# A change to a kernel

A Trainium2 kernel in Tile. Each change is traced through the code before it is run; then its result is given, and at the end why.

## The inputs

From the reference program:

~~~python
D_MODEL = 1024
BATCH = 1
SEQ = 1024
DEPTH = 2
GRID_W = 64
CTX_LEN = 256
HEAD_DIM = 64
GLA_HEADS = 4
GLA_DK = 32
GLA_DV = 64
GLA_QK = GLA_HEADS * GLA_DK
GLA_V = GLA_HEADS * GLA_DV
GLA_GATE_RANK = 16
GLA_GATE_TAU = 16.0
GLA_CHUNK = 64
GMLP_GROUPS = 4
GMLP_GDIM = 64
GMLP_WIDTH = GMLP_GROUPS * GMLP_GDIM
GMLP_CHUNK = 128
SWA_HEADS = 8
SWA_KV_HEADS = 2
SWA_REP = SWA_HEADS // SWA_KV_HEADS
SWA_Q = SWA_HEADS * HEAD_DIM
SWA_KV = SWA_KV_HEADS * HEAD_DIM
SWA_WINDOW = 128
ROPE_AXIS_DIM = HEAD_DIM // 2
ROPE_THETA = 10000.0
MIX_WIDTH = GLA_V + GMLP_WIDTH + SWA_Q
IN_SPLITS = (GLA_QK, GLA_QK, GLA_V, GLA_V, 2 * GLA_GATE_RANK, 2 * GMLP_WIDTH, SWA_Q, SWA_KV, SWA_KV)
IN_COLS = 2 * GLA_QK + 2 * GLA_V + 2 * GLA_GATE_RANK + 2 * GMLP_WIDTH + SWA_Q + 2 * SWA_KV
D_FF = -(-8 * D_MODEL // (3 * 256)) * 256
kernel_name = 'hybrid_dit_gla_gmlp_swa'
_first_inputs = setup_inputs
_narrow_inputs = setup_inputs
~~~

The reference program's inputs, by name, type and shape:

~~~text
x: float32 [1, 1024, 1024]
c: float32 [1, 1024]
ctx: float32 [1, 256, 1024]
c_ctx: float32 [1024]
mod_w: float32 [2, 1024, 6144]
mod_b: float32 [2, 6144]
n1_pre: float32 [2, 1024]
n1_post: float32 [2, 1024]
n2_pre: float32 [2, 1024]
n2_post: float32 [2, 1024]
w_in: float32 [2, 1024, 2080]
w_out: float32 [2, 1024, 1024]
gla_wa2: float32 [2, 2, 16, 128]
gla_ba: float32 [2, 2, 128]
gla_norm: float32 [2, 64]
gmlp_ln_g: float32 [2, 256]
gmlp_ln_b: float32 [2, 256]
gmlp_ws: float32 [2, 4, 128, 128]
gmlp_bs: float32 [2, 4, 128]
gmlp_out_g: float32 [2, 256]
swa_sink: float32 [2, 8]
swa_out_g: float32 [2, 512]
ffn_w_gu: float32 [2, 1024, 5632]
ffn_w_down: float32 [2, 2816, 1024]
~~~

## The kernel

This version passes the check below. Parts that the changes do not touch are left out, as marked.

~~~python
import itertools
import numpy as np
import concourse.bass as bass
from concourse import mybir
F32 = mybir.dt.float32
F32R = mybir.dt.float32r
U8 = mybir.dt.uint8
I32 = mybir.dt.int32
AF = mybir.ActivationFunctionType
ALU = mybir.AluOpType
AX = mybir.AxisListType
PSUM = bass.MemoryType.PSUM
D = 1024
DEPTH = 2
P = 128
KC = 8
FF = 2816
NFC = FF // P
# ... lines 19 to 26 stand in the diff
HALVES = ((0, 5), (5, 10))
MX = {"c": 0, "l": 1}
def constants():
    c = {}
    c["ident"] = np.eye(P, dtype=np.float32)
    r = np.arange(64)
    fr = np.concatenate([r, r])
    isf = np.arange(P) < 64
# ... lines 35 to 84 left out
    nxt = np.where(j <= q, 0.0, BIG).astype(np.float32)
    z = np.zeros((P, P), np.float32)
    c["swm"] = np.concatenate([prev, z, nxt, z, z, prev, z], axis=1)
    inv = np.power(np.float32(10000.0), -np.arange(0, 32, 2, dtype=np.float32) / np.float32(32))
    tok = np.arange(1024)
    pos = np.stack([(tok // 64), (tok % 64)]).astype(np.float32)
    d = np.arange(P) % 64
    ang = pos[d // 32] * inv[d % 16][:, None]
# ... lines 93 to 98 stand in the diff
    live = [[0, total, gen] for total, gen in streams]
    while live:
        live.sort(key=lambda x: x[0] / x[1])
# ... lines 102 to 109 left out
class Net:
# ... lines 111 to 113 left out
        self.mode, self.mode_load, self.mode_insts = None, None, []
        self.sums = []
# ... lines 116 to 118 left out
    def t(self, pool, tag, shape, dt=F32, bufs=None):
        kw = {} if bufs is None else {"bufs": bufs}
        return pool.tile(list(shape), dt, tag=tag, name=self.nm(tag), **kw)
    def b2(self):
        return self.t(self.ps, "b2", [P, 1024], bufs=2)
    def b1(self):
        return self.t(self.ps, "b1", [P, 512], bufs=4)
    def act(self, out, in_, func, **kw):
        nc, tc = self.nc, self.tc
        mode = {AF.Exp: "natural_log_exp_and_others", AF.Ln: "natural_log_exp_and_others",
                AF.Gelu: "gelu_and_others", AF.Silu: "silu_and_others"}[func]
        if mode != self.mode:
            ld = nc.scalar.preload_act_table_set(mode)
            for p in self.mode_insts:
                self.order(ld, p)
            self.mode, self.mode_load, self.mode_insts = mode, ld, []
        r = nc.scalar.activation(out, in_, func, **kw)
        self.order(r, self.mode_load)
        self.mode_insts.append(r)
        return r
    def order(self, later, earlier):
        self.tc.add_manual_dep(later.ins, earlier.ins.name,
                               mybir.DependencyInfo(mybir.DependencyClass.NoSync, mybir.DependencyReason.DATA))
# ... lines 142 to 153 stand in the diff
        nc.vector.tensor_sub(l[:, :width], sv, h[:, :width].bitcast(F32))
        return h, l
    def cols(self, w, l, k0, k1, c0, c1):
        return w[l, k0 * P : k1 * P, c0:c1].rearrange("(k p) n -> p k n", p=P)
    def mm3(self, out, ah, al, bh, bl, first, last):
        mm = self.nc.tensor.matmul
        mm(out, ah, bh, start=first, stop=False)
        mm(out, ah, bl, start=False, stop=False)
        mm(out, al, bh, start=False, stop=last)
    def rstd(self, ss, n, scale, eps, out=None):
        nc, pl = self.nc, self.small
        v = self.t(pl, "rs_v", [P, 8], bufs=4)[:, :n]
        y = self.t(pl, "rs_y", [P, 8], bufs=4)[:, :n]
        b = self.t(pl, "rs_b", [P, 8], bufs=4)[:, :n]
        o = self.t(pl, "rs_o", [P, 8], bufs=8)[:, :n] if out is None else out
        nc.vector.tensor_scalar(v, ss, scale, eps, op0=ALU.mult, op1=ALU.add)
        nc.vector.tensor_scalar(y.bitcast(I32), v.bitcast(I32), -0.5, 1597463007.0, op0=ALU.mult, op1=ALU.add)
        for s_ in range(3):
            if n == 1:
                nc.vector.scalar_tensor_tensor(b, y, y, v, op0=ALU.mult, op1=ALU.mult)
            else:
                nc.vector.tensor_mul(b, y, y)
                nc.vector.tensor_mul(b, b, v)
            nc.vector.tensor_scalar(b, b, -0.5, 1.5, op0=ALU.mult, op1=ALU.add)
            nc.vector.tensor_mul(o if s_ == 2 else y, y, b)
        return o
    def sumsq(self, src, junk, tag="ssq"):
        s = self.t(self.small, tag, [P, 1], bufs=6)
        self.nc.scalar.activation(junk, src, AF.Square, accum_out=s)
        return s
    def first_stats(self, i):
        xt = self.t(self.fix, "xt", [P, D], bufs=2)
        self.nc.sync.dma_start(xt, self.x_src(0, i))
        jk = self.t(self.fix, "ht", [P, D], bufs=2)
        self.nc.scalar.activation(jk, xt, AF.Square, accum_out=self.ss[0][:, i : i + 1])
    def mod_setup(self):
# ... lines 190 to 199 left out
        self.c4 = self.t(self.const, "c4", [P, KC, 4], F32R)
        self.c4z = self.t(self.const, "c4z", [P, KC, 4])
        nc.vector.memset(self.c4z, 0.0)
        for m in range(2):
            h, l = self.c4[:, :, 2 * m], self.c4[:, :, 2 * m + 1]
# ... lines 205 to 214 stand in the diff
            yield from self.mod_piece(way, l, j, split)
        self.mod_rest()
    def mod_rest(self):
        if self.late:
            self.late()
        self.late = None
    def mod_piece(self, way, l, j, split):
        nc, a = self.nc, self.a
# ... lines 223 to 235 stand in the diff
        todo = [(n, k) for n in range(2) for k in range(KC)]
        ready = []
        def load():
            if todo:
                n, k = todo.pop(0)
                st = next(spare[0]) if way == "both" else self.t(pool, "ms", [P, 512], bufs=staged)
                nc.sync.dma_start(st, a["mod_w"][l, k * P : (k + 1) * P, j * D + n * 512 : j * D + (n + 1) * 512])
                ready.append(st)
        def finish(n, sums):
# ... lines 245 to 276 stand in the diff
        for n in range(2):
            if way == "pe":
                ps = self.b1()
            elif way == "both":
# ... lines 281 to 284 left out
            for k in range(KC):
# ... lines 286 to 290 left out
                if way == "pe":
                    parts = [(self.c4z, st)]
                    if k in split:
# ... lines 294 to 296 left out
                        parts = [(self.c4, h), (self.c4, lo)]
# ... lines 298 to 300 left out
                for m in range(2):
# ... lines 302 to 309 left out
                    else:
                        nc.vector.scalar_tensor_tensor(x, st, c, x, op0=ALU.mult, op1=ALU.add)
            self.mod_rest()
            self.late = lambda n=n, sums=ps if way == "pe" else acc: finish(n, sums)
    def gates(self, l, j, pool, need_ctx):
        out = []
        for m in range(2 if need_ctx else 1):
            g = self.t(pool, f"gate{m}", [P, D], bufs=1)
# ... lines 318 to 327 stand in the diff
        for k in range(KC):
            nc.tensor.transpose(ps[:, k * P : (k + 1) * P], xt[:, k * P : (k + 1) * P], self.ident)
        return ps.rearrange("p (k t) -> p k t", k=KC)
    def modulate(self, src, slot, m, sc, sh):
        nc = self.nc
        hh, hl = self.H
        h = self.t(self.fix, "ht", [P, D], bufs=2).rearrange("p (k t) -> p k t", k=KC)
        for k in range(KC):
# ... lines 336 to 386 left out
    def load(self, upto):
# ... lines 388 to 391 left out
        while len(self.have) < min(upto, len(pieces)):
            k0, k1, cs = pieces[len(self.have)]
            kk, nn = k1 - k0, sum(c[1] - c[0] for c in cs)
            st = self.t(self.wp, "ws", [P, D], bufs=2)
            sv = st[:, : kk * nn].rearrange("p (k n) -> p k n", k=kk)
# ... lines 397 to 412 left out
    def project(self, l, half, w, st, uv, nxt, freed=None, spare=()):
        nc, a = self.nc, self.a
        need_ctx = l < self.layers - 1
        t0, t1 = half
        n = (t1 - t0) * P
        hh, hl = self.H
# ... lines 419 to 421 left out
        def fm(c0, rng):
# ... lines 423 to 425 left out
            parts = 2 if m > 512 else 1
            sz = m // parts
            out = []
            for p_ in range(parts):
                o = ps[:, p_ * 512 : p_ * 512 + sz]
                s = slice(rng[0] + p_ * sz, rng[0] + (p_ + 1) * sz)
                for k in range(KC):
                    ks = slice(k * P, (k + 1) * P)
# ... lines 434 to 437 left out
        def tm(nn, tiles):
            parts = []
# ... lines 440 to 443 left out
            for i in tiles:
                ps = self.b1()
                s = slice((i - t0) * P, (i - t0 + 1) * P)
                for k in range(KC):
                    self.mm3(ps[:, :nn], hh[:, k, s], hl[:, k, s], parts[k][0], parts[k][1], k == 0, k == KC - 1)
                yield i, ps
        alltiles = range(t0, t1)
        ltiles = alltiles if need_ctx else range(max(t0, CT), t1)
        nl = len(ltiles)
# ... lines 453 to 459 stand in the diff
        for hf in range(2):
            for i, ps in tm(256, ltiles):
                nc.scalar.copy(uv[:, i - t0, hf * 256 : hf * 256 + 256], ps[:, :256])
                yield 2.6
        self.act(uv[:, j0 : j0 + nl, :], uv[:, j0 : j0 + nl, :], AF.Gelu)
        ag = self.t(self.small, "bna", [P, 5, 2], bufs=2)
        for i in ltiles:
            bs_ = self.t(self.small, "bns", [P, 6], bufs=2)
            nc.vector.bn_stats(bs_, uv[:, i - t0, 256:512])
            nc.vector.bn_aggr(ag[:, i - t0, :], bs_)
        r = self.rstd(ag[:, j0 : j0 + nl, 1], nl, 1.0, 1e-5)
        for i in ltiles:
            v = uv[:, i - t0, 256:512]
            nc.vector.tensor_scalar(v, v, ag[:, i - t0, 0:1], r[:, i - t0 - j0 : i - t0 - j0 + 1], op0=ALU.subtract, op1=ALU.mult)
            nc.vector.tensor_mul(v, v, self.lng)
            nc.vector.tensor_add(v, v, self.lnb)
        for _ in spare:
# ... lines 477 to 502 stand in the diff
        rsin = self.t(w, "rsin", [P, 640], bufs=1)
        nc.sync.dma_start(rcos[:, :rn], a["rcos"][:, r0 : r0 + rn])
        nc.sync.dma_start(rsin[:, :rn], a["rsin"][:, r0 : r0 + rn])
        def rope(o, s, scale, dst):
            ht = self.t(self.fix, "ht", [P, D], bufs=2)
            raw = ht[:, 0:384]
            m = s.stop - s.start
            nc.scalar.mul(raw[:, :m], o, scale)
# ... lines 511 to 517 left out
            p0 = g0 + l0 - CT * P - r0
# ... lines 519 to 525 left out
        for o, s in (yield from fm(1824, full)):
            rope(o, s, 1.0, kr[:, s])
            gs = slice(t0 * P + s.start, t0 * P + s.stop)
            for g in range(2):
                src = kr[g * 64 : g * 64 + 64, s]
                same = st["kh"][g][g * 64 : g * 64 + 64, gs]
                for d in (same, st["kh"][g][64 - g * 64 : 128 - g * 64, gs]):
# ... lines 533 to 538 stand in the diff
        for c in range(4):
            for o, s in (yield from fm(1312 + c * P, lat)):
                rope(o, s, -0.125, st["sq"][:, c, t0 * P + s.start : t0 * P + s.stop])
            if c == 0:
                ps = self.b2()
                for i in alltiles:
                    nc.tensor.transpose(ps[:, (i - t0) * P : (i - t0 + 1) * P], vr[:, (i - t0) * P : (i - t0 + 1) * P], self.ident)
                pv = ps[:, :n].rearrange("p (t g d) -> p t g d", g=2, d=64)
                sv = st["sv"][:, t0:t1]
                nc.scalar.copy(sv[:, :, :, 0, :], pv)
                nc.vector.tensor_sub(sv[:, :, :, 1, :], pv, sv[:, :, :, 0, :].bitcast(F32))
# ... lines 550 to 553 left out
        for i, ps in tm(256, ltiles):
# ... lines 555 to 561 left out
            nc.vector.tensor_mul(g3, g3, self.gnorm.unsqueeze(1).to_broadcast([P, 4, 64]))
            nc.sync.dma_start(self.gsp[i], ge)
            yield 2.6
            if nxt:
                nxt[i - t0]()
                yield 1.0
# ... lines 568 to 574 stand in the diff
        z = ps[:, P : 3 * P]
        for b in range(2):
            nc.tensor.matmul(z[:, b * P : (b + 1) * P], ct[:, b, :], st["wa2"], start=True, stop=True)
        e = st["lg"][:, i, :]
# ... lines 579 to 582 left out
    def gla_local(self, l, i, w, st, full):
        nc = self.nc
        mm = nc.tensor.matmul
# ... lines 586 to 594 left out
        n_ = 0
# ... lines 596 to 620 left out
        ep = self.t(w, "ep", [P, 1024], bufs=1)
        for b in range(2):
            pp = self.b1()
            for n_, x in enumerate((lh, ll)):
                mm(pp, x[:, b, :], self.gdp, start=(n_ == 0), stop=(n_ == 1))
            self.act(ep[:, b * 512 : (b + 1) * 512], pp, AF.Exp, scale=1.0 / 16)
        qk = self.t(w, "qk", [P, 1024], bufs=1)
        sh4 = [P, 16, 8, 8]
        nc.gpsimd.tensor_mul(qk.rearrange("p (b s t) -> p b s t", s=8, t=8),
                             q.rearrange("p (b t) -> p b t", t=8).unsqueeze(2).to_broadcast(sh4),
                             k.rearrange("p (b s) -> p b s", s=8).unsqueeze(3).to_broadcast(sh4))
        nc.vector.tensor_mul(qk, qk, ep)
        yield 0.9
        el = self.t(w, "el", [P, 1024], bufs=1)
        for b in range(2):
            pl = self.b1()
            for n_, x in enumerate((lh, ll)):
                mm(pl, x[:, b, :], self.gdl[:, b, :], start=(n_ == 0), stop=(n_ == 1))
# ... lines 639 to 647 stand in the diff
        yield 0.9
        pcmp = self.b1()
        qv = qk.rearrange("p (x t) -> p x t", t=8)
        for j in range(8):
            mm(pcmp[:, j * 4 : j * 4 + 4], qv[:, :, j], self.hsel, start=True, stop=True)
        att = self.t(w, "att", [P, 4, P], bufs=2)
        nc.vector.tensor_mul(att.rearrange("p h (b t) -> p h b t", t=8),
# ... lines 655 to 672 stand in the diff
        nc.vector.tensor_mul(k, q, ei[:, 1, :])
        nc.vector.tensor_mul(q, q, ei[:, 0, :])
        nc.scalar.copy(v, po[:, :256])
        yield 0.9
    def gla_scan(self, st):
        st["before"] = [{}, {}]
        for d, order in ((0, list(range(TT))), (1, [1, 0] + list(range(TT - 1, CT - 1, -1)))):
            s = None
            for j, i in zip(order, order[1:]):
                o = st["ds"][:, j, d * 64 : d * 64 + 64]
                if s is not None:
                    self.nc.vector.scalar_tensor_tensor(o, s, st["dec"][:, j, d : d + 1], o, op0=ALU.mult, op1=ALU.add)
                s = st["before"][d][i] = o
    def gla_final(self, pair, w, st):
        nc = self.nc
        ss = self.t(self.small, "oss", [P, 2, 4], bufs=2)
        for n, i in enumerate(pair):
            bd = self.t(w, f"lv{i % 2}", [P, 4, P], bufs=2).rearrange("p h (d e) -> p h d e", d=2)
# ... lines 691 to 700 stand in the diff
            sq = self.t(w, "osq", [P, 256], bufs=1)
            nc.scalar.activation(sq, o, AF.Square)
            nc.vector.tensor_reduce(ss[:, n, :], sq.rearrange("p (h e) -> p h e", h=4), axis=AX.X, op=ALU.add)
            yield 0.9
        r = self.rstd(ss.rearrange("p n h -> p (n h)"), 8, 1.0 / 64, 1e-6)
        for n, i in enumerate(pair):
# ... lines 707 to 713 left out
    def gla_stream(self, l, w, st, need_ctx):
        def tiles(par):
            for i in range(par, TT, 2):
                yield from self.gla_local(l, i, w, st, need_ctx or i >= CT)
        a, b = tiles(0), tiles(1)
        for _ in range(4):
            yield next(a)
        live = [b, a]
        while live:
            for g in list(live):
                try:
                    yield next(g)
                except StopIteration:
                    live.remove(g)
        self.gla_scan(st)
        yield 0.1
        for i in range(0 if need_ctx else CT, TT, 2):
            yield from self.gla_final((i, i + 1), w, st)
    def swa_stream(self, l, w, st, blocks):
        nc = self.nc
        blk = {}
        def begin(i):
            qs = self.t(w, "qs", [P, 8, P], F32R, bufs=2)
            qe = qs.rearrange("p (c o) t -> p c o t", o=2)
            src = st["sq"][:, :, i * P : (i + 1) * P]
            for o in range(2):
                a, b = slice(64 * o, 64 * o + 64), slice(64 - 64 * o, 128 - 64 * o)
                nc.scalar.copy(qe[a, :, o, :], src[a])
                nc.gpsimd.tensor_sub(qe[b, :, o, :], src[a], qe[a, :, o, :].bitcast(F32))
            if i < CT:
                tiles, mask = [0, 1], None
            elif i < TT - 1:
                tiles = [j for j in (i - 1, i, i + 1) if j >= CT] + [0, 1]
                mask = self.swm[:, (5 - len(tiles)) * P : 640]
            else:
                tiles = [0, 1, i - 1, i]
                mask = self.swm[:, 384:896]
            s = lambda n: self.t(self.small, n, [P, 8], bufs=3)
            blk[i] = dict(qs=qs, tiles=tiles, mask=mask, W=len(tiles) * P, mn=s("mn"), ls=s("ls"), p={}, pt={},
                          co=self.t(w, "co", [P, 512], bufs=CO))
# ... lines 754 to 772 left out
        def turn(i, h):
# ... lines 774 to 776 left out
            n = len(b["tiles"])
# ... lines 778 to 782 left out
            pv = pt[:, : n * P].rearrange("p (j q) -> p j q", q=P)
# ... lines 784 to 789 left out
            n = len(b["tiles"])
            for j, kt in enumerate(b["tiles"]):
# ... lines 792 to 796 left out
        def back(i, hp):
            b = blk[i]
            po, ot = b["po"], b["ot"]
            for h2 in range(2):
                nc.tensor.transpose(po[:, 256 + h2 * P : 256 + (h2 + 1) * P], ot[:, h2 * P : (h2 + 1) * P], self.ident)
            pv = po[:, 256:].rearrange("p (h x d) -> p h x d", h=2, x=2)
            co = b["co"][:, hp * P : (hp + 1) * P].rearrange("p (h d) -> p h d", h=2)
            nc.scalar.copy(co, pv[:, :, 0, :])
            nc.vector.tensor_add(co, co, pv[:, :, 1, :])
# ... lines 806 to 811 stand in the diff
            nc.vector.tensor_sub(es, b["mn"], self.sink)
            self.act(es, es, AF.Exp)
            nc.vector.tensor_add(ls, ls, es)
            nc.vector.reciprocal(ls, ls)
            c3 = co.rearrange("p (h e) -> p h e", h=8)
            nc.vector.tensor_mul(c3, c3, ls.unsqueeze(2).to_broadcast([P, 8, 64]))
# ... lines 818 to 824 stand in the diff
        for u in range(len(units) + B):
            if u < len(units):
                scores(*units[u])
                if u % 8 == 4 and u + 4 < len(units):
                    begin(units[u + 4][0])
# ... lines 830 to 866 left out
    def post(self, pool, i, y, gates, src, dst, ss, final):
        nc = self.nc
        xt = self.t(pool, "xp", [P, D], bufs=1)
# ... lines 870 to 880 left out
        if ss is not None:
            self.sums.append((y, ss[:, i : i + 1]))
    def stats_of_sums(self):
        for y, s in self.sums:
            self.nc.scalar.activation(self.t(self.fix, "ht", [P, D], bufs=2), y, AF.Square, accum_out=s)
        self.sums.clear()
    def open_hp(self):
        self.n += 1
# ... lines 889 to 894 stand in the diff
    def layer(self, l):
        nc, tc, a = self.nc, self.tc, self.a
        need_ctx = l < self.layers - 1
        tp = lambda n, side: tc.tile_pool(name=f"{n}{l}", bufs=1, reuse_waits="tile", side=side)
        with tp("ss", "left") as sp_:
# ... lines 900 to 906 stand in the diff
            with tp("pj", "left") as pj:
                uv = self.t(sp_, "uv", [P, 5, 512], bufs=1)
                self.proj_consts(l, pj)
                st["wa2"], st["ct"] = self.gate_consts(l, sp_)
                spare = ()
                def proj():
                    nxt = self.normed(2 * l, lambda i: self.x_src(l, i), range(5, TT), l, 0)
# ... lines 914 to 919 left out
                streams = [(300.0, proj())]
                if l == 0:
                    sq, lg = st["sq"][:, :, 640:1152], st["lg"][:, 5:, :].rearrange("p t n -> p (t n)")
                    self.mring = ([lg[:, 0:512], lg[:, 512:1024]], [[sq[:, m, :], sq[:, m + 2, :]] for m in range(2)], [st["q"][:, 640:1152]]), 2
                    spare = self.mod_stream("both", [(0, j) for j in (2, 3, 4)])
                    streams += [(20.0, stats()), (MP, spare)]
                merge(*streams)
            self.close_hp()
            with tp("sw", "left") as sp, tp("ga", "right") as gp:
                self.gla_consts(l, gp)
# ... lines 930 to 936 stand in the diff
            streams = [(420.0 * (2 if need_ctx else 1.6), self.ffn(l, fp, need_ctx))]
            if l + 1 < self.layers:
                streams.append((MF, self.mod_stream("dve", [(0, 5)] + [(l + 1, j) for j in (1, 0, 2, 3, 4, 5)])))
                self.mring = fp, 2
            merge(*streams)
    def ffn(self, l, fp, need_ctx):
        nc, a = self.nc, self.a
        halves = [list(range(*x)) for x in (HALVES if need_ctx else ((CT, 6), (6, TT)))]
        G = 4
        hh, hl = self.H
        WO, WG, WD = a["w_out"], a["ffn_w_gu"], a["ffn_w_down"]
# ... lines 948 to 954 stand in the diff
        def cats(tiles):
            return [lambda slot=slot, i=i: cat_tile(slot, i) for slot, i in enumerate(tiles)]
        queue = [c for _ in halves for c in range(NFC)]
        ready = []
        def ahead():
# ... lines 960 to 972 stand in the diff
        for hi, tiles in enumerate(halves):
            done = lambda ti, i: self.post(fp, i, yas[ti], gates, self.x_src(l, i), self.x1[l][i], self.ss[2 * l + 1], False)
            yield from self.down_group([hh[:, k, :] for k in range(4)], [hl[:, k, :] for k in range(4)], w0, tiles, yas, True, None, None)
            if hi == 0:
                w0 = [self.split(row(WO, k), D) for k in range(4)]
            else:
                ahead()
            yield from self.down_group([hh[:, k, :] for k in range(4, 8)], [hl[:, k, :] for k in range(4, 8)], w1, tiles, yas, False, done,
                                       cats(halves[1]) if hi == 0 else norm2[0])
            if hi == 0:
                w1 = [self.split(row(WO, k), D, **seconds) for k in range(4, 8)]
        groups = [range(0, NFC % G)] + [range(c, c + G) for c in range(NFC % G, NFC, G)]
        final = l == self.layers - 1
# ... lines 986 to 1015 stand in the diff
                    nxt = norm2[hi + 1]
                elif last and not final:
                    nxt = self.normed(2 * l + 2, lambda i: self.x_src(l + 1, i), range(5), l + 1, 0)
                    self.plan(l + 1)
                if last and hi == 0:
                    gates = self.gates(l, 5, fp, need_ctx)
                done = lambda ti, i: self.post(fp, i, yas[ti], gates, self.x1[l][i], self.x_dst(l, i),
# ... lines 1023 to 1037 left out
        self.gog = self.bcast(pj, "gog", a["gmlp_out_g"][l], 256)
        self.gbs = self.t(pj, "gbs", [P, 4])
        nc.sync.dma_start(self.gbs, a["gmlp_bs"][l].rearrange("g p -> p g"))
        self.wsT = None
    def spatial_weights(self, l, pj):
        nc, a = self.nc, self.a
        ws = self.t(self.fix, "xt", [P, D], bufs=2)[:, :512].rearrange("p (g q) -> p g q", g=4)
        nc.sync.dma_start(ws, a["gmlp_ws"][l].rearrange("g p q -> p g q"))
        self.wsT = self.t(pj, "wsT", [P, 4, P])
        ps = self.b1()
        for g in range(4):
            nc.tensor.transpose(ps[:, g * P : (g + 1) * P], ws[:, g, :], self.ident)
# ... lines 1050 to 1059 stand in the diff
        nc, a = self.nc, self.a
        t = self.t(pool, "uv", [P, 5, 512], F32R, bufs=1)
        self.gdp, self.gdl, self.gdi = t[:, 0, :], t[:, 1:3, :], t[:, 3:5, :]
# ... lines 1063 to 1078 left out
    def swa_consts(self, l, sp):
        nc, a = self.nc, self.a
        self.swg = self.t(sp, "swg", [P, 512])
        for tag, n, dt, bufs in (("co", 512, F32, CO), ("ot", 256, F32, 2), ("pth", 1280, F32R, 2), ("ptl", 1280, F32R, 2),
                                 ("pe", 640, F32, 4), ("qs", 1024, F32R, 2)):
# ... lines 1084 to 1086 left out
        nc.sync.dma_start(self.swg, a["swa_out_g"][l].unsqueeze(0).to_broadcast([P, 512]))
    def run(self):
        nc, tc, a = self.nc, self.tc, self.a
        with tc.tile_pool(name="const", bufs=1) as self.const, tc.tile_pool(name="fix", bufs=1) as self.fix, \
             tc.tile_pool(name="small", bufs=2) as self.small, \
             tc.tile_pool(name="ps", bufs=1, space=PSUM) as self.ps:
            self.ident = self.t(self.const, "ident", [P, P])
# ... lines 1094 to 1099 stand in the diff
            self.gsp = [tc.dram_tile([P, 256], F32, name=f"gsp{i}") for i in range(TT)]
            self.x1 = [[tc.dram_tile([P, D], F32, name=f"x1_{l}_{i}") for i in range(TT)] for l in range(self.layers)]
            self.xs = [None] + [[tc.dram_tile([P, D], F32, name=f"xs_{l}_{i}") for i in range(TT)] for l in range(1, self.layers)]
            self.gdr = {(l, j): tc.dram_tile([2, D], F32, name=f"gate_{l}_{j}") for l in range(self.layers) for j in (2, 5)}
            self.ss = [self.t(self.const, f"ss{x}", [P, TT]) for x in range(2 * self.layers)]
            self.mods = {}
            self.open_hp()
            with tc.tile_pool(name="boot", bufs=1, reuse_waits="tile") as bp:
                self.mring = bp, 12
                self.mod_setup()
                x = self.first(5, bp)
# ... lines 1111 to 1116 stand in the diff
            for l in range(self.layers):
                self.layer(l)
            self.close_hp()
_INS = ["x", "c", "ctx", "c_ctx", "mod_w", "mod_b", "n1_pre", "n1_post", "n2_pre", "n2_post", "w_in", "w_out",
# ... lines 1121 to 1135 left out
~~~

## The check

Each version is built for the chip and then run in the instruction-level simulator with its race detector on. The run must end, and the outputs must be finite and agree with the reference within bounds. A version can fail by a data race, a semaphore race, a deadlock, NaN or inf, wrong values, a read of memory that it has not written, or a refusal by the build. The simulator fills memory that was never written with NaN and refuses most reads of bytes that still belong to an earlier tile. Tile gives a tile its slot at its first write; tiles of one tag take their slots in the order in which the code first writes them, while other ready work may be reordered; a deadlock over slots is found when the kernel is built.

## Change 1, to the kernel above

~~~diff
--- before.py
+++ after.py
@@ -19,8 +19,10 @@
 TT = 10
 CT = 2
 BIG = 1.0e30
-GS, MP, MF = 125.0, 80.0, 112.0
+GS, MP, MF = (125.0, 125.0), 75.0, 105.0
 LATE = 3
+HPO = 400
+WPO = (("wl", F32R, 4), ("wh", F32R, 4), ("ws", F32, 2))
 SPL = (0, 2, 4, 6)
 CO = 2
 TVB = 3, 5, 6
@@ -93,6 +95,7 @@
     sgn = np.where((d % 32) < 16, -1.0, 1.0).astype(np.float32)
     c["rcos"] = np.cos(ang).astype(np.float32)
     c["rsin"] = (np.sin(ang) * sgn[:, None]).astype(np.float32)
+    c["fold"] = np.tile(np.eye(32, dtype=np.float32), (4, 1))
     c["sel"] = (np.arange(4)[:, None] // 2 == np.arange(2)[None, :]).astype(np.float32)
     return c
 def merge(*streams):
@@ -142,12 +145,12 @@
     def tap(self, name, src):
         if name in self.dbg:
             self.nc.gpsimd.dma_start(self.dbg[name], src)
-    def split(self, src, width, tags=("wh", "wl"), bufs=4, pool=None):
+    def split(self, src, width, tags=("wh", "wl"), bufs=4, pool=None, queue=None):
         nc = self.nc
         pool = pool or self.wp
         st = self.t(self.wp, "ws", [P, D], bufs=2)
         sv = st[:, :width]
-        nc.sync.dma_start(sv if len(src.shape) == 2 else sv.rearrange("p (k n) -> p k n", k=src.shape[1]), src)
+        (queue or nc.sync).dma_start(sv if len(src.shape) == 2 else sv.rearrange("p (k n) -> p k n", k=src.shape[1]), src)
         h = self.t(pool, tags[0], [P, D], F32R, bufs=bufs)
         l = self.t(pool, tags[1], [P, D], F32R, bufs=bufs)
         nc.scalar.copy(h[:, :width], sv)
@@ -205,10 +208,6 @@
             nc.scalar.copy(h, s[:, m, :])
             nc.vector.tensor_sub(l, s[:, m, :], h.bitcast(F32))
             nc.vector.tensor_copy(self.c4z[:, :, 2 * m], s[:, m, :])
-        self.one = self.t(self.const, "one", [P, 2, 2])
-        nc.vector.memset(self.one, 0.0)
-        for m in range(2):
-            nc.vector.memset(self.one[:, m, m : m + 1], 1.0)
     def mod_stream(self, way, pieces, split=()):
         self.late = None
         for l, j in pieces:
@@ -223,13 +222,14 @@
         gain = {1: "n1_pre", 4: "n2_pre", 2: "n1_post", 5: "n2_post"}.get(j)
         gate = j in (2, 5)
         col = lambda v: v.rearrange("(k p) -> p k", p=P)
-        if not gate:
-            o = self.t(self.const, f"mod{l}{j}", [P, KC, 2], bufs=1)
-            bc = self.t(self.small, "biascol", [P, KC], bufs=2)
-            nc.sync.dma_start(bc, col(a["mod_b"][l, j * D : (j + 1) * D]))
-            if gain:
-                g = self.t(self.small, "gaincol", [P, KC], bufs=2)
-                nc.sync.dma_start(g, col(a[gain][l]))
+        om = self.t(self.const, "gate" if gate else f"mod{l}{j}", [P, 2, KC], bufs=1)
+        o = om.rearrange("p m k -> p k m")
+        bc = self.t(self.small, "biascol", [P, KC], bufs=2)
+        nc.sync.dma_start(bc, col(a["mod_b"][l, j * D : (j + 1) * D]))
+        if gain:
+            g = self.t(self.small, "gaincol", [P, KC], bufs=2)
+            nc.sync.dma_start(g, col(a[gain][l]))
+        sums32 = self.t(self.small, "modr", [P, 64], bufs=1)
         pool, staged = self.mring
         if way == "both":
             spare = [itertools.cycle(x) for x in pool]
@@ -245,32 +245,38 @@
             if way == "pe":
                 rows = self.t(self.fix, "ht", [P, D], bufs=2)[0:4, :512]
                 nc.scalar.copy(rows, sums[0:4, :])
+                ps = self.b1()[:, :8].rearrange("p (k m) -> p k m", m=2)
+                for k in range(4):
+                    nc.tensor.matmul(ps[:, k, :], rows[:, k * P : (k + 1) * P], self.sel, start=True, stop=True)
+                write(slice(4 * n, 4 * n + 4), ps)
+                return
+            turned = self.t(self.fix, "ht", [P, D], bufs=2)
+            for m in range(2):
+                nc.vector.transpose(turned[:, m * 512 : (m + 1) * 512], sums[m])
+            nc.vector.tensor_reduce(sums32[:, 32 * n : 32 * n + 32], turned.rearrange("p (x r) -> p x r", r=32), axis=AX.X, op=ALU.add)
+            if n == 0:
+                return
             ps = self.b1()
+            x = sums32.rearrange("p (x b) -> p b x", b=4)
+            for b in range(4):
+                nc.tensor.matmul(ps[32 * b : 32 * b + 32, :16], self.fold, x[:, b, :], start=True, stop=True)
+            pv = ps[:, :16].rearrange("p (n m k) -> p n k m", n=2, m=2)
+            for n_ in range(2):
+                write(slice(4 * n_, 4 * n_ + 4), pv[:, n_])
             if gate:
-                if way == "pe":
-                    nc.tensor.matmul(ps[0:2, :], self.sel, rows, start=True, stop=True)
-                for m in range(2 if way != "pe" else 0):
-                    nc.tensor.matmul(ps[0:2, :], self.one[:, m, :], sums[m], start=(m == 0), stop=(m == 1))
-                gr = self.t(self.fix, "ht", [P, D], bufs=2)[0:2, :].rearrange("p (x n) -> p x n", x=2)
-                nc.sync.dma_start(gr[:, 0, :], a["mod_b"][l, j * D + n * 512 : j * D + (n + 1) * 512].unsqueeze(0).to_broadcast([2, 512]))
-                nc.sync.dma_start(gr[:, 1, :], a[gain][l, n * 512 : (n + 1) * 512].unsqueeze(0).to_broadcast([2, 512]))
-                nc.vector.tensor_add(gr[:, 0, :], gr[:, 0, :], ps[0:2, :])
-                nc.vector.tensor_mul(gr[:, 0, :], gr[:, 0, :], gr[:, 1, :])
-                nc.sync.dma_start(self.gdr[l, j][:, n * 512 : (n + 1) * 512], gr[:, 0, :])
-                return
-            for k in range(4):
-                ks = slice(k * P, (k + 1) * P)
-                if way == "pe":
-                    nc.tensor.matmul(ps[:, 2 * k : 2 * k + 2], rows[:, ks], self.sel, start=True, stop=True)
-                else:
-                    for m in range(2):
-                        nc.tensor.matmul(ps[:, 2 * k + m : 2 * k + m + 1], sums[m][:, ks], self.one[:, 0, 0:1], start=True, stop=True)
-            ov = o[:, 4 * n : 4 * n + 4, :]
-            wide = lambda v: v[:, 4 * n : 4 * n + 4].unsqueeze(2).to_broadcast([P, 4, 2])
-            nc.vector.tensor_add(ov, ps[:, :8].rearrange("p (k m) -> p k m", m=2), wide(bc))
-            if gain:
+                nc.tensor.transpose(ps[0:16, P : 2 * P], om.rearrange("p m k -> p (m k)"), self.ident)
+                rows = self.t(self.fix, "ht", [P, D], bufs=2)[0:16, :P]
+                nc.scalar.copy(rows, ps[0:16, P : 2 * P])
+                nc.sync.dma_start(self.gdr[l, j].rearrange("m (k p) -> (m k) p", p=P), rows)
+        def write(ks, ps):
+            ov = o[:, ks, :]
+            wide = lambda v: v[:, ks].unsqueeze(2).to_broadcast([P, 4, 2])
+            nc.vector.tensor_add(ov, ps, wide(bc))
+            if gate:
+                nc.vector.tensor_mul(ov, ov, wide(g))
+            elif gain:
                 nc.vector.scalar_tensor_tensor(ov, ov, 1.0, wide(g), op0=ALU.add, op1=ALU.mult)
-            if n == 1:
+            if ks.stop == KC:
                 self.mods[l, j] = o
         for _ in range(staged - 1):
             load()
@@ -318,10 +324,10 @@
             self.nc.sync.dma_start(g, self.gdr[l, j][m : m + 1, :].to_broadcast([P, D]))
             out.append(g)
         return out
-    def turned(self, src, r):
+    def turned(self, src, r, queue=None):
         nc = self.nc
         xt = self.t(self.fix, "xt", [P, D], bufs=2)
-        nc.sync.dma_start(xt, src)
+        (queue or nc.sync).dma_start(xt, src)
         if r is not None:
             nc.vector.tensor_scalar_mul(xt, xt, r)
         ps = self.b2()
@@ -453,7 +459,7 @@
         j0 = ltiles[0] - t0
         for i, ps in tm(288, alltiles):
             nc.scalar.copy(st["v"][:, i, :], ps[:, :256])
-            nc.scalar.copy(st["code"][:, i, :], ps[:, 256:288])
+            nc.scalar.copy(st["code"][:, i % 5, :], ps[:, 256:288])
             yield 2.8
         for o, s in (yield from fm(128, full)):
             nc.scalar.copy(st["k"][:, t0 * P + s.start : t0 * P + s.stop], o)
@@ -477,26 +483,6 @@
             pass
         for o, s in (yield from fm(0, lat)):
             nc.scalar.mul(st["q"][:, t0 * P + s.start : t0 * P + s.stop], o, 32.0 ** -0.5)
-        if self.wsT is None:
-            self.spatial_weights(l, w)
-        for g in range(4):
-            ps = self.b1()
-            vs = uv[:, j0 : j0 + nl, 256 + g * 64 : 320 + g * 64]
-            us = uv[:, j0 : j0 + nl, g * 64 : g * 64 + 64]
-            pv = ps[:, : nl * 64].rearrange("p (t c) -> p t c", c=64)
-            nc.tensor.matmul(pv, self.wsT[:, g, :], vs, start=True, stop=True)
-            nc.vector.scalar_tensor_tensor(us, pv, self.gbs[:, g : g + 1], us, op0=ALU.add, op1=ALU.mult)
-        yield 2.2
-        ss = self.t(self.small, "gss", [P, 5], bufs=2)
-        for i in ltiles:
-            nc.scalar.activation(uv[:, i - t0, 256:512], uv[:, i - t0, 0:256], AF.Square, accum_out=ss[:, i - t0 : i - t0 + 1])
-        r = self.rstd(ss[:, j0 : j0 + nl], nl, 1.0 / 256, 1e-6)
-        for i in ltiles:
-            u = uv[:, i - t0, 0:256]
-            nc.vector.scalar_tensor_tensor(u, u, r[:, i - t0 - j0 : i - t0 - j0 + 1], self.gog, op0=ALU.mult, op1=ALU.mult)
-            nc.sync.dma_start(self.cat[i][:, 256:512], u)
-        if freed:
-            freed()
         r0 = max(0, t0 - CT) * P
         rn = (t1 - CT) * P - r0
         rcos = self.t(w, "rcos", [P, 640], bufs=1)
@@ -533,6 +519,26 @@
                     nc.scalar.copy(d, src)
                 for d in (st["kl"][g][0:64, gs], st["kl"][g][64:128, gs]):
                     nc.vector.tensor_sub(d, src, same.bitcast(F32))
+        if self.wsT is None:
+            self.spatial_weights(l, w)
+        for g in range(4):
+            ps = self.b1()
+            vs = uv[:, j0 : j0 + nl, 256 + g * 64 : 320 + g * 64]
+            us = uv[:, j0 : j0 + nl, g * 64 : g * 64 + 64]
+            pv = ps[:, : nl * 64].rearrange("p (t c) -> p t c", c=64)
+            nc.tensor.matmul(pv, self.wsT[:, g, :], vs, start=True, stop=True)
+            nc.vector.scalar_tensor_tensor(us, pv, self.gbs[:, g : g + 1], us, op0=ALU.add, op1=ALU.mult)
+        yield 2.2
+        ss = self.t(self.small, "gss", [P, 5], bufs=2)
+        for i in ltiles:
+            nc.scalar.activation(uv[:, i - t0, 256:512], uv[:, i - t0, 0:256], AF.Square, accum_out=ss[:, i - t0 : i - t0 + 1])
+        r = self.rstd(ss[:, j0 : j0 + nl], nl, 1.0 / 256, 1e-6)
+        for i in ltiles:
+            u = uv[:, i - t0, 0:256]
+            nc.vector.scalar_tensor_tensor(u, u, r[:, i - t0 - j0 : i - t0 - j0 + 1], self.gog, op0=ALU.mult, op1=ALU.mult)
+            nc.sync.dma_start(self.cat[i][:, 256:512], u)
+        if freed:
+            freed()
         vr = self.t(w, "kr", [P, 640], bufs=1)
         for o, s in (yield from fm(1952, full)):
             nc.scalar.copy(vr[:, s], o)
@@ -568,7 +574,7 @@
     def log_gates(self, i, st):
         nc = self.nc
         ps = self.b1()
-        nc.tensor.transpose(ps[0:32, 0:P], st["code"][:, i, :], self.ident)
+        nc.tensor.transpose(ps[0:32, 0:P], st["code"][:, i % 5, :], self.ident)
         ct = st["ct"][i % 2]
         for d in range(2):
             nc.scalar.copy(ct[32 * d : 32 * d + 32, :, 64 * d : 64 * d + 64], ps[0:32, 0:P].rearrange("p (b t) -> p b t", b=2))
@@ -639,9 +645,10 @@
             self.act(el[:, b * 512 : (b + 1) * 512], pl, AF.Exp, scale=1.0 / 16)
         e5 = el.rearrange("p (b x l t) -> p x l b t", b=2, x=2, l=4)
         qkl = []
+        LVE = nc.vector, nc.vector
         for n_, src in enumerate((q, k)):
             o = self.t(w, f"lv{n_}", [P, 4, P], bufs=2)
-            nc.vector.tensor_mul(o.rearrange("p l (b t) -> p l b t", b=2), e5[:, n_],
+            LVE[n_].tensor_mul(o.rearrange("p l (b t) -> p l b t", b=2), e5[:, n_],
                                  src.rearrange("p (b t) -> p b t", b=2).unsqueeze(1).to_broadcast([P, 4, 2, 64]))
             qkl.append(o)
         ql, kl = qkl
@@ -655,18 +662,19 @@
                              pcmp[:, :32].rearrange("p (j h) -> p h j", h=4).unsqueeze(2).to_broadcast([P, 4, 16, 8]),
                              self.gm8.rearrange("p (b t) -> p b t", t=8).unsqueeze(1).to_broadcast([P, 4, 16, 8]))
         yield 1.7
-        for h in range(4):
-            pa = self.b1()
-            hs = slice(32 * h, 32 * h + 32)
-            mm(pa[:, 0:P], kl[hs, 1, :], ql[hs, 1, :], start=True, stop=True)
-            for lv, n in ((2, 32), (3, 64)):
-                for s0 in range(0, P, n):
-                    t0 = s0 ^ n
-                    mm(pa[s0 : s0 + n, t0 : t0 + n], kl[hs, lv, s0 : s0 + n], ql[hs, lv, t0 : t0 + n], start=True, stop=True)
-            mm(pa[:, P : 2 * P], kl[hs, 0, :], ql[hs, 0, :], start=True, stop=True)
+        for h0 in (0, 2):
+            pa = self.b1().rearrange("p (x h t) -> p x h t", x=2, h=2)
+            for h in range(2):
+                hs = slice(32 * (h0 + h), 32 * (h0 + h) + 32)
+                mm(pa[:, 0, h, :], kl[hs, 1, :], ql[hs, 1, :], start=True, stop=True)
+                for lv, n in ((2, 32), (3, 64)):
+                    for s0 in range(0, P, n):
+                        t0 = s0 ^ n
+                        mm(pa[s0 : s0 + n, 0, h, t0 : t0 + n], kl[hs, lv, s0 : s0 + n], ql[hs, lv, t0 : t0 + n], start=True, stop=True)
+                mm(pa[:, 1, h, :], kl[hs, 0, :], ql[hs, 0, :], start=True, stop=True)
+                yield 0.9
             for n_ in range(2):
-                nc.vector.copy_predicated(att[:, h, :], self.gml[:, n_ * P : (n_ + 1) * P], pa[:, n_ * P : (n_ + 1) * P])
-            yield 0.9
+                nc.vector.copy_predicated(att[:, h0 : h0 + 2, :], self.gml[:, n_, :, :], pa[:, n_])
         po = self.b1()
         for h in range(4):
             mm(po[:, h * 64 : h * 64 + 64], att[:, h, :], v[:, h * 64 : h * 64 + 64], start=True, stop=True)
@@ -691,10 +699,11 @@
             ps = self.b1()
             tk = slice(i * P, (i + 1) * P)
             pv = ps[:, :256].rearrange("p (h e) -> p h e", h=4)
+            BDE = nc.gpsimd
             terms = [(d, x[:, tk]) for d, x in enumerate((st["q"], st["k"])) if i in st["before"][d]]
             for x_, (d, q) in enumerate(terms):
-                for h in range(4):
-                    nc.scalar.mul(bd[:, h, d, :], st["before"][d][i], self.hsel[:, h : h + 1])
+                BDE.tensor_mul(bd[:, :, d, :], st["before"][d][i].unsqueeze(1).to_broadcast([P, 4, 64]),
+                               self.hsel.unsqueeze(2).to_broadcast([P, 4, 64]))
                 nc.tensor.matmul(pv, q, bd[:, :, d, :], start=(x_ == 0), stop=(x_ == len(terms) - 1))
             o = st["v"][:, i, :]
             nc.vector.tensor_add(o, o, ps[:, :256])
@@ -806,6 +815,7 @@
             if hp == 3:
                 finish(i)
         def finish(i):
+            QF = nc.gpsimd if i == blocks[-1] else nc.sync
             b = blk.pop(i)
             ls, co = b["ls"], b["co"]
             es = self.t(self.small, "es", [P, 8], bufs=2)
@@ -818,7 +828,7 @@
             c2 = self.t(self.fix, "ht", [P, D], bufs=2)[:, :512]
             r = self.rstd(self.sumsq(co, c2), 1, 1.0 / 512, 1e-6)
             nc.vector.scalar_tensor_tensor(co, co, r, self.swg, op0=ALU.mult, op1=ALU.mult)
-            nc.sync.dma_start(self.cat[i][:, 512:1024], co)
+            QF.dma_start(self.cat[i][:, 512:1024], co)
         units = [(i, h) for i in blocks for h in range(8)]
         begin(blocks[0])
         T, V, B = TVB
@@ -889,6 +899,8 @@
         self.hp_cm = [self.tc.tile_pool(name=f"{x}{self.n}", bufs=1, reuse_waits="tile", side="right") for x in ("hp", "wp")]
         hp, self.wp = [x.__enter__() for x in self.hp_cm]
         self.H = [self.t(hp, x, [P, KC, 640], F32R) for x in ("hh", "hl")]
+        for tag, dt, bufs in WPO:
+            self.t(self.wp, tag, [P, D], dt, bufs=bufs)
     def close_hp(self):
         for x in self.hp_cm[::-1]:
             x.__exit__(None, None, None)
@@ -900,7 +912,7 @@
             st = {
                 "kh": [self.t(sp_, f"kh{g}", [P, TT * P], F32R) for g in range(2)],
                 "kl": [self.t(sp_, f"kl{g}", [P, TT * P], F32R) for g in range(2)],
-                "code": self.t(sp_, "code", [P, TT, 32]), "lg": self.t(sp_, "lg", [P, TT, 256]), "v": self.t(sp_, "v", [P, TT, 256]),
+                "code": self.t(sp_, "code", [P, 5, 32]), "lg": self.t(sp_, "lg", [P, TT, 256]), "v": self.t(sp_, "v", [P, TT, 256]),
                 "q": self.t(sp_, "q", [P, TT * P]), "k": self.t(sp_, "k", [P, TT * P]),
                 "sv": self.t(sp_, "sv", [P, TT, 2, 2, 64], F32R), "sq": self.t(sp_, "sq", [P, 4, TT * P]),
             }
@@ -930,7 +942,7 @@
                 self.swa_consts(l, sp)
                 st.update({"ds": self.t(gp, "ds", [P, TT, P]), "dec": self.t(gp, "dec", [P, TT, 2])})
                 blocks = list(range(0 if need_ctx else CT, TT))
-                streams = [(GS, self.gla_stream(l, gp, st, need_ctx)), ((len(blocks) * 8 + 4) * 1.8, self.swa_stream(l, sp, st, blocks))]
+                streams = [(GS[l], self.gla_stream(l, gp, st, need_ctx)), ((len(blocks) * 8 + 4) * 1.8, self.swa_stream(l, sp, st, blocks))]
                 merge(*streams)
         self.open_hp()
         with tp("ff", "left") as fp:
@@ -948,7 +960,7 @@
         row = lambda w, k: w[l, k * P : (k + 1) * P, :]
         seconds = dict(tags=("dh", "dl"), pool=fp)
         def cat_tile(slot, i):
-            pv = self.turned(self.cat[i], None)
+            pv = self.turned(self.cat[i], None, QC)
             s = slice(slot * P, (slot + 1) * P)
             nc.scalar.copy(hh[:, :, s], pv)
             nc.vector.tensor_sub(hl[:, :, s], pv, hh[:, :, s].bitcast(F32))
@@ -960,13 +972,15 @@
             if queue:
                 c = queue.pop(0)
                 ready.append([self.split(self.cols(WG, l, 0, KC, f * FF + c * P, f * FF + (c + 1) * P), D) for f in range(2)])
+        Q0, Q1, QC = None, None, None
         early = cats(halves[0])
         for f in early[:2]:
             f()
-        w0 = [self.split(row(WO, k), D) for k in range(4)]
+        with self.tc.high_priority(offset=HPO):
+            w0 = [self.split(row(WO, k), D, queue=Q0) for k in range(4)]
         for f in early[2:]:
             f()
-        w1 = [self.split(row(WO, k), D, **seconds) for k in range(4, 8)]
+        w1 = [self.split(row(WO, k), D, queue=Q1, **seconds) for k in range(4, 8)]
         gates = self.gates(l, 2, fp, need_ctx)
         yas = [self.t(fp, f"ya{t_}", [P, D]) for t_ in range(5)]
         norm2 = [self.normed(2 * l + 1, lambda i: self.x1[l][i], tiles, l, 3) for tiles in halves]
@@ -986,30 +1000,44 @@
         for hi, tiles in enumerate(halves):
             n = len(tiles) * P
             for gi, cs in enumerate(groups):
-                parts = 2 if n > 512 or gi == 0 else 1
-                sz = n // parts
                 ghs, gls, wts = [], [], []
-                for c in cs:
+                def product(pair, ci, p0, p1):
+                    s, sz = slice(p0, p1), p1 - p0
+                    ps = self.b2()
+                    for wi, (wh, wl) in enumerate(pair):
+                        for k in range(KC):
+                            ks = slice(k * P, (k + 1) * P)
+                            self.mm3(ps[:, wi * 512 : wi * 512 + sz], wh[:, ks], wl[:, ks], hh[:, k, s], hl[:, k, s], k == 0, k == KC - 1)
+                    sg = self.t(fp, "sg", [P, 512], bufs=2)[:, :sz]
+                    self.act(sg, ps[:, :sz], AF.Silu)
+                    nc.vector.tensor_mul(sg, sg, ps[:, 512 : 512 + sz])
+                    nc.scalar.copy(ghs[ci][:, s], sg)
+                    nc.vector.tensor_sub(gls[ci][:, s], sg, ghs[ci][:, s].bitcast(F32))
+                    return 6.5 * sz / 320
+                def begin():
                     pair = ready.pop(0)
+                    for x, o in (("gh", ghs), ("gl", gls)):
+                        o.append(self.t(fp, x, [P, 640], F32R, bufs=5))
+                    return pair
+                if gi == 0:
+                    pairs = [begin()]
                     ahead()
-                    gh = self.t(fp, "gh", [P, 640], F32R, bufs=5)
-                    gl = self.t(fp, "gl", [P, 640], F32R, bufs=5)
-                    for p_ in range(parts):
-                        s = slice(p_ * sz, (p_ + 1) * sz)
-                        ps = self.b2()
-                        for wi, (wh, wl) in enumerate(pair):
-                            for k in range(KC):
-                                ks = slice(k * P, (k + 1) * P)
-                                self.mm3(ps[:, wi * 512 : wi * 512 + sz], wh[:, ks], wl[:, ks], hh[:, k, s], hl[:, k, s], k == 0, k == KC - 1)
-                        sg = self.t(fp, "sg", [P, 512], bufs=2)[:, :sz]
-                        self.act(sg, ps[:, :sz], AF.Silu)
-                        nc.vector.tensor_mul(sg, sg, ps[:, 512 : 512 + sz])
-                        nc.scalar.copy(gh[:, s], sg)
-                        nc.vector.tensor_sub(gl[:, s], sg, gh[:, s].bitcast(F32))
-                        yield 6.5 * sz / 320
-                    ghs.append(gh)
-                    gls.append(gl)
-                    wts.append(self.split(row(WD, c), D, **seconds))
+                    pairs.append(begin())
+                    for ci in range(2):
+                        yield product(pairs[ci], ci, 0, n - 256)
+                    wts.append(self.split(row(WD, cs[0]), D, **seconds))
+                    yield product(pairs[0], 0, n - 256, n)
+                    ahead()
+                    wts.append(self.split(row(WD, cs[1]), D, **seconds))
+                    yield product(pairs[1], 1, n - 256, n)
+                else:
+                    parts = 2 if n > 512 else 1
+                    for ci, c in enumerate(cs):
+                        pair = begin()
+                        ahead()
+                        for p_ in range(parts):
+                            yield product(pair, ci, p_ * n // parts, (p_ + 1) * n // parts)
+                        wts.append(self.split(row(WD, c), D, **seconds))
                 last = gi == len(groups) - 1
                 nxt = None
                 if last and hi + 1 < len(halves):
@@ -1050,10 +1078,11 @@
         nc.scalar.copy(self.wsT, ps.rearrange("p (g q) -> p g q", g=4))
     def gla_consts(self, l, gp):
         nc, a = self.nc, self.a
-        self.gml = self.t(gp, "gml", [P, 256], U8)
+        self.gml = self.t(gp, "gml", [P, 2, 2, P], U8)
         mt = self.t(self.fix, "xt", [P, D], bufs=2)[:, :256]
         nc.sync.dma_start(mt, a["gml"])
-        nc.vector.tensor_copy(self.gml, mt)
+        for h in range(2):
+            nc.vector.tensor_copy(self.gml[:, :, h, :], mt.rearrange("p (x t) -> p x t", x=2))
         self.gm8 = self.t(gp, "gm8", [P, P])
         nc.sync.dma_start(self.gm8, a["gm8"])
     def decay_consts(self, pool):
@@ -1094,6 +1123,7 @@
             nc.sync.dma_start(self.ident, a["ident"])
             self.hsel = self.t(self.const, "hsel", [P, 4])
             nc.sync.dma_start(self.hsel, a["hsel"])
+            self.fold = self.t(self.const, "fold", [P, 32])
             self.sel = self.t(self.const, "sel", [4, 2])
             nc.sync.dma_start(self.sel, a["sel"])
             self.cat = [tc.dram_tile([P, D], F32, name=f"cat{i}") for i in range(TT)]
@@ -1111,6 +1141,7 @@
                 for _ in range(5):
                     next(x)
                 merge((18.0, self.mod_stream("pe", [(0, 1), (0, 0)], SPL)), (11.0, itertools.islice(x, 6)))
+                nc.sync.dma_start(self.fold, a["fold"])
                 self.plan(0)
                 for _ in x:
                     pass
~~~

### Trace

1. Hunks in order.
- Constants: `GS` tuple, `HPO`, `WPO`, a `fold` matrix [128, 32].
- `split`, `turned`: optional `queue`.
- `self.one` removed.
- `mod_piece`: `om` [P, 2, KC], `sums32` (tag "modr"), new `finish` and `write`; tags "ht", "b1", "gate".
- `st["code"]` cut to 5 slots, index `i % 5`.
- gMLP block moved after the `kr` rope.
- `gla_local`: two heads share one `b1` tile `pa`; `gml` becomes [P, 2, 2, P].
- `gla_final`: `bd` built on GpSimd.
- Last `cat` store on the GpSimd queue.
- `open_hp`: unwritten tiles; `high_priority` round `w0`.
- FFN group 0 reordered; tags "wh", "wl" (4), "gh", "gl" (5), "dh", "dl".
- `fold` allocated, loaded after the boot merge.

2. `fold` and `one`. The "pe" branch returns before `self.fold`. The load is coded after the "pe" merge and before `self.layer(0)`, where "both" first reads it. Every printed use of `self.one` is removed with it.

3. `finish`, non-pe values. The DVE transpose works on 32×32 blocks: `turned[32a+c, m*512+32j+r] = sums[m][32a+r, 32j+c]`. The reduce over r gives `sums32[32a+c, 32n+16m+j]`. With `x = 8n+4m+k`, `b = j % 4`, `j = 4k+b`. The fold matmul sums over a and writes `ps[32b+c, x]`, column `128k+32b+c` of half n, which is partition `32b+c` of chunk k. `pv` is [P, 2, 4, 2] and matches `ov` [P, 4, 2]. All 64 columns of `sums32` exist only at n = 1, and `if n == 0: return` holds the matmuls until then. The four matmuls use all 128 rows and four column quadrants: column tiles, which may share a bank.

4. Gate path. `om` is fully written by two `write` calls, transposed to `ps[0:16, 128:256]`, with row `m*8+k`; the store uses `(m k) p`. The orders agree. The PE write follows DVE reads in the same tile, a two-engine pair that Tile serialises.

5. One-slot tags across pieces. Does the next piece's `sums32` or "gate" tile need the slot while the earlier `finish` is pending? The next `sums32` is first written in its own `finish(0)`, which runs after `self.mod_rest()` has run the earlier `finish(1)`. Gate pieces 2 and 5 are not adjacent to each other in either list, and a slot is taken at the first write. No cycle forms.

6. `code`. Half 2 writes slot `5 % 5 = 0`, which held tile 0. Correctness needs `log_gates(0..4)` coded before that write. The callers of `log_gates` are in lines left out, so this stays undecided.

7. Moved gMLP block. It uses `r`, `uv`, `ltiles`, `j0`. `r` is reassigned inside the block before use, and `r0`, `rn` are separate names. The `g` loop variable is rebound. `uv` is untouched by the printed rope lines, and `freed()` still follows the last read of `uv`.

8. `gla_local` attention, layout. `pa` is one `b1` tile, [128, 512] fp32, 2 KiB per partition, one bank. Columns are `x*256 + h*128 + t`. For h0 = 0: head 0 writes columns 0–127 and 256–383, head 1 writes 128–255 and 384–511. Each matmul has `start=True, stop=True`, which clears bits but not data, and nothing accumulates, so values survive. `gml[:, n_]` is [P, 2, 128], the same mask for both heads, both copies written in `gla_consts`.

9. Which row tiles write that bank? `hs = slice(32 * (h0 + h), ...)` is the partition range of both operands, and the row position follows the operands' start partition. h0 = 0: h = 0 is rows 0–31, h = 1 rows 32–63. h0 = 2: rows 64–95, then 96–127. Before the change each head took `pa = self.b1()`, so one row tile owned each bank. Now the last matmul of h = 0, `mm(pa[:, 1, h, :], kl[hs, 0, :], ...)`, writes columns 256–383 on all four quadrants from row tile 0. The first matmul of h = 1, `mm(pa[:, 0, h, :], kl[hs, 1, :], ...)`, writes columns 128–255 on all four quadrants from row tile 32. Bank and quadrants are the same.

10. Does anything order these two? The Trainium skill, "PSUM — Partial Sum Buffer", states that different row tiles may not access one bank at the same time, that software must synchronise them, and that such a pair in one bank × quadrant raises the collision error. Both are 32-row by 128-column matmuls, so the tiling mode is the same. Matmuls complete in program order, but those in different row groups run overlapped. Tile gives two TensorE instructions queue order only. The old `copy_predicated` after each head is now moved behind both heads, so no other engine touches `pa` in between. The `yield 0.9` lets other streams add instructions, yet these do not touch `pa` and put no wait on head 0's completion before head 1. The pair is unsynchronised, first in layer 0, tile 0, where `need_ctx` is true, and again for h0 = 2 and every later tile that reaches the head loop.

11. `gla_final`. `bd`, `ds` and `hsel` are SBUF fp32, legal for GpSimd. Shapes are [P, 4, 64] on all three operands, and `bd[p,h,e] = before[p,e] * hsel[p,h]` as before.

12. FFN group 0, "wh"/"wl" with 4 slots, `22 % 4 = 2` chunks. Pair 0 holds 2 slots; `ahead()` loads pair 1 into the other 2. The second `ahead()` comes after `product(pairs[0], 0, n - 256, n)`, pair 0's last reader, so pair 2 waits on earlier work only. Chunk 2 then pops pair 2 and loads pair 3 after pair 1's last product. Widths: n = 640 gives 384 and 256; n = 512 gives 256 and 256; all fit 512 columns, and together they cover `0:n` of `gh`, `gl`. `ahead()` is called twice in group 0, as before.

13. Remaining items. The GpSimd `cat` store is a plain fp32 DMA tracked through the DRAM tile. The `WPO` tiles repeat the tags, dtypes and bufs of `split` and are never written, so they take no slot. Under `high_priority`, same-tag first writes keep code order. SBUF changes are small: `code` shrinks 640 bytes, `gml` grows 256, `fold` 128, "modr" 256, "gate" 64, and `one` is gone.

14. Weighing. Steps 2–5, 7 and 11–13 close; step 6 hangs on unseen lines. Step 10 finds two TensorE writes from different row tiles into one PSUM bank with no wait between them, present in every `gla_local` call that reaches the head loop. The forecast is a PSUM bank conflict on `pa` in layer 0, reported as a data race; a build refusal of the same pair is the lesser possibility.

Verdict before the run: it fails with a data race (chance of passing: 27 in 100).

### Result

The version failed with a data race.

~~~text
PsumBankConflict: PSUM bank conflict (core 0): PE WRITE(b1_511_3792) and the earlier PE WRITE(b1_511_3792) both use PSUM bank 0, partitions 0-31, and nothing orders them: the earlier instruction is PE instruction #2001 and engine PE is only synchronized with PE instructions through #1991. PSUM collision: two Tensor Engine matmuls from different row tiles (stationary operands at SBUF partitions 0 and 32, tiling mode 32x128) write the same PSUM bank quadrant (partitions 0-127 and 0-127) without ordering. The PE array runs different row tiles of one tiling mode concurrently; on trn2 this is NRT error 1004 (PSUM_COLLISION) at 4 or more fp32 columns per matmul and silently wrong sums at 1-2 columns.
Prior Instruction I-3800 :  PE Matmult out=[dt.float32@b1_511_3792_set+256:[[512, 128], [1, 128]]] in=[dt.float32@lv0_489_3719_set:[[512, 32], [1, 128]], dt.float32@lv1_490_3721_set:[[512, 32], [1, 128]]] start_tensor_calc=True stop_tensor_calc=True tile_size=(32, 128) tile_position=(0, 0) 
Current Instruction I-3832 :  PE Matmult out=[dt.float32@b1_511_3792_set+128:[[512, 128], [1, 128]]] in=[dt.float32@lv0_489_3719_set+16512:[[512, 32], [1, 128]], dt.float32@lv1_490_3721_set+16512:[[512, 32], [1, 128]]] start_tensor_calc=True stop_tensor_calc=True tile_size=(32, 128) tile_position=(32, 0) 
~~~

## Why change 1 failed

Another version passed the same check. Against the failing version (the hunks that bear on the fault; 8 others are left out):

~~~diff
--- before.py
+++ after.py
@@ -662,19 +667,18 @@
                              pcmp[:, :32].rearrange("p (j h) -> p h j", h=4).unsqueeze(2).to_broadcast([P, 4, 16, 8]),
                              self.gm8.rearrange("p (b t) -> p b t", t=8).unsqueeze(1).to_broadcast([P, 4, 16, 8]))
         yield 1.7
-        for h0 in (0, 2):
-            pa = self.b1().rearrange("p (x h t) -> p x h t", x=2, h=2)
-            for h in range(2):
-                hs = slice(32 * (h0 + h), 32 * (h0 + h) + 32)
-                mm(pa[:, 0, h, :], kl[hs, 1, :], ql[hs, 1, :], start=True, stop=True)
-                for lv, n in ((2, 32), (3, 64)):
-                    for s0 in range(0, P, n):
-                        t0 = s0 ^ n
-                        mm(pa[s0 : s0 + n, 0, h, t0 : t0 + n], kl[hs, lv, s0 : s0 + n], ql[hs, lv, t0 : t0 + n], start=True, stop=True)
-                mm(pa[:, 1, h, :], kl[hs, 0, :], ql[hs, 0, :], start=True, stop=True)
-                yield 0.9
+        for h in range(4):
+            pa = self.b1()
+            hs = slice(32 * h, 32 * h + 32)
+            mm(pa[:, 0:P], kl[hs, 1, :], ql[hs, 1, :], start=True, stop=True)
+            for lv, n in ((2, 32), (3, 64)):
+                for s0 in range(0, P, n):
+                    t0 = s0 ^ n
+                    mm(pa[s0 : s0 + n, t0 : t0 + n], kl[hs, lv, s0 : s0 + n], ql[hs, lv, t0 : t0 + n], start=True, stop=True)
+            mm(pa[:, P : 2 * P], kl[hs, 0, :], ql[hs, 0, :], start=True, stop=True)
             for n_ in range(2):
-                nc.vector.copy_predicated(att[:, h0 : h0 + 2, :], self.gml[:, n_, :, :], pa[:, n_])
+                nc.vector.copy_predicated(att[:, h, :], self.gml[:, n_ * P : (n_ + 1) * P], pa[:, n_ * P : (n_ + 1) * P])
+            yield 0.9
         po = self.b1()
         for h in range(4):
             mm(po[:, h * 64 : h * 64 + 64], att[:, h, :], v[:, h * 64 : h * 64 + 64], start=True, stop=True)
@@ -1078,11 +1082,10 @@
         nc.scalar.copy(self.wsT, ps.rearrange("p (g q) -> p g q", g=4))
     def gla_consts(self, l, gp):
         nc, a = self.nc, self.a
-        self.gml = self.t(gp, "gml", [P, 2, 2, P], U8)
+        self.gml = self.t(gp, "gml", [P, 256], U8)
         mt = self.t(self.fix, "xt", [P, D], bufs=2)[:, :256]
         nc.sync.dma_start(mt, a["gml"])
-        for h in range(2):
-            nc.vector.tensor_copy(self.gml[:, :, h, :], mt.rearrange("p (x t) -> p x t", x=2))
+        nc.vector.tensor_copy(self.gml, mt)
         self.gm8 = self.t(gp, "gm8", [P, P])
         nc.sync.dma_start(self.gm8, a["gm8"])
     def decay_consts(self, pool):
~~~

In `gla_local` the change gives two heads one PSUM tile, `pa = self.b1().rearrange("p (x h t) -> p x h t", x=2, h=2)`: 512 fp32 columns, one bank. `hs` puts head 0's operands at partition 0 and head 1's at partition 32, two row tiles of the 32x128 mode. I-3800 is head 0's last matmul, `mm(pa[:, 1, 0, :], ...)`, at column 256. I-3832 is head 1's first, `mm(pa[:, 0, 1, :], ...)`, at column 128; its operand offset 16512 is 32 × 512 + 128, partition 32, level 1. Both write partitions 0-127. TensorE is synchronized only through #1991 and the earlier write is #2001.

The deciding rule comes from the Trainium skill, "PSUM — Partial Sum Buffer", and the message agrees: different row tiles may not write one bank at once, and software must order them. Disjoint columns do not help.

The original kernel has the same matmuls, protected by `pa = self.b1()` inside `for h in range(4)`. Each head has its own tile, and a later head gets that bank only after `copy_predicated` has read it. The passing version restores that loop and the [P, 256] `gml` it indexes, which cures the fault.

For such a pair at 128 columns the same page and the message give error 1004.

The trace in hindsight. The forecast was right. Steps 9 and 10 decided it: they named head 0's write to columns 256–383 from row tile 0 and head 1's write to columns 128–255 from row tile 32, the pair in the message, with no wait between them.

Step 6 rested on left-out lines and was left undecided; it stays undecided, since eight hunks of the passing version are not printed and may touch `code`. For the same reason the passing run does not confirm steps 2–5, 7 and 11–13, and the failing run reported only the bank conflict.

To carry over. When a change packs several matmul outputs into one PSUM tile, compare the start partitions of their operands: matmuls from different row tiles of one tiling mode that write the same 32-partition quadrant need separate banks, or a wait or an explicit drain between them, even when their columns are disjoint.
